# A change to a kernel

A Trainium2 kernel in raw Bass. Each change is traced through the code before it is run; then its result is given, and at the end why.

## The inputs

From the reference program:

~~~python
D_MODEL = 1024
BATCH = 1
SEQ = 256
DEPTH = 1
CHUNK = 64
HG_HEADS = 8
HG_DK = 64
HG_DV = 64
HG_WIDTH = HG_HEADS * HG_DK
CONV_WIDTH = 512
CONV_K = 3
N_BRANCH = 2
PEER_HEADS = 8
PEER_NKEYS = 128
PEER_N = PEER_NKEYS * PEER_NKEYS
PEER_QDIM = 256
PEER_HALF = PEER_QDIM // 2
PEER_TOPK = 16
PEER_BLOCK = 128
EPS = 1e-6
IN_SPLITS = [HG_WIDTH] * 4 + [CONV_WIDTH] * 3 + [N_BRANCH * D_MODEL]
IN_COLS = sum(IN_SPLITS)
DEPTH_2 = 2
HEAD_DIM = 64
SB_HEADS = 8
SB_WIDTH = SB_HEADS * HEAD_DIM
POOL_WINDOWS = (2, 4, 8, 16)
POOL_WIDTH = D_MODEL // 2
POOL_GROUP = POOL_WIDTH // len(POOL_WINDOWS)
EVEN_IN = 3 * SB_WIDTH + POOL_WIDTH
EVEN_MIX = SB_WIDTH + POOL_WIDTH
MOBA_HEADS = D_MODEL // HEAD_DIM
MOBA_WIDTH = MOBA_HEADS * HEAD_DIM
MOBA_BLOCK = 256
MOBA_TOPK = 3
MOBA_QCHUNK = 16
Q_BLOCK = 128
D_FF = 2816
N_EVEN = (DEPTH_2 + 1) // 2
N_ODD = DEPTH_2 // 2
RMS_EPS = 1e-6
_drawn_inputs = setup_inputs
def setup_inputs(seed=0):
    out = dict(first_inputs(seed))
    for name, value in second_inputs(seed + 1).items():
        if name != "x":
            out[name + "_2"] = value
    return out
def setup_inputs(seed=0):
    import zlib
    import numpy as np
    out = dict(_drawn_inputs(seed))
    spreads = {}
    factors = {'hg_lb_logits': 3.942, 'hg_out_norm_g': 3.575, 'norm_ffn_g': 2.842}
    for name, (base, spread) in spreads.items():
        noise = np.random.default_rng([zlib.crc32(name.encode()), seed]).standard_normal(out[name].shape)
        drawn = base * np.exp(spread * noise) if base else spread * noise
        out[name] = __import__('jax').numpy.asarray(drawn.astype(out[name].dtype))
    for name, factor in factors.items():
        out[name] = (out[name] * factor).astype(out[name].dtype)
    return out
~~~

## The kernel

This version passes the check below. Parts that the changes do not touch are left out, as marked.

~~~python
from contextlib import ExitStack
import numpy as np
import concourse.bass as bass
from concourse import mybir
from concourse.alu_op_type import AluOpType as ALU
STOP = None
ACT = mybir.ActivationFunctionType
AX_X = mybir.AxisListType.X
F32 = mybir.dt.float32
F32R = mybir.dt.float32r
U32 = mybir.dt.uint32
BF16 = mybir.dt.bfloat16
P = 128
T = 256
D = 1024
KT = D // P
TT = T // P
# ... lines 18 to 20 left out
NKEYS = 128
# ... lines 22 to 25 left out
D_FF = 2816
FT = D_FF // P
# ... lines 28 to 30 left out
RING = 4
# ... lines 32 to 39 left out
ENDS = {"mix": "w_out", "peer": "peer", "ffn0": "ffn0", "even": "even_out", "ffn1": "ffn1",
# ... lines 41 to 81 left out
SHUFFLED = {"even_in": 16, "qkv": 16}
EARLY, U_BUFFERS = 20, 4
EARLY_IN_CHOICE = 10
EARLY_AT = {7: 0, 10: 1, 12: 2, 15: 3}
EARLY_AT_END = 3
GATES_AT = 10
LOOP_STEPS = NKEYS - EARLY
# ... lines 89 to 91 left out
RAW, W_HI, W_LO = 0, RING * D, 2 * RING * D
H_HI = 3 * RING * D
H_LO = H_HI + KT * T
MID = H_LO + KT * T
COLS = MID + 5 * 2 * T
ONES = COLS + P
RSTD = ONES + 2 * P
# ... lines 99 to 109 left out
def stream_plan():
    names = [n for n, _ in STREAM]
    end = names.index(ENDS[STOP or "all"]) + 1
    first, at = {}, 0
    for name, n in STREAM[:end]:
        first[name] = at
# ... lines 116 to 119 left out
def ring_plan():
    first, at = stream_plan()
    if "peer" not in first:
        return first, at
    after = first["peer"] + 2 * NKEYS
# ... lines 125 to 136 left out
def build(nc, stream, x_in, cols_in, ones_in, keys_in, wpool_in, mixc_in, attc_in, out):
    first, NSLAB = ring_plan()
# ... lines 139 to 142 left out
    at = 0
    for name, n in (("w_in", 44), ("branch", 8), ("w_out", 8), ("wquery", 16), ("even_in", 16),
                    ("pooled", 4), ("even_out", 8), ("qkv", 24), ("w_o", 8)):
        if name in first or name == "pooled" and "even_in" in first:
            tile_at[name] = at
            at += n
    def source(n):
        if 8 <= n < 16:
            return n + 4 if n < MIX_V else n - 4
        i = n - first.get("qkv", NSLAB)
        if 0 <= i < V_SLABS:
            return n - i + 8 * (i % 2) + i // 2 + EARLY
        i = n - first.get("even_in", NSLAB)
        if 0 <= i < POOL_SLABS:
# ... lines 157 to 162 stand in the diff
            return first["peer"] + min(2 * (n - first["peer"] - LOOP_STEPS) + 2, 2 * NKEYS - 1)
        return n
    def second_slab(s):
# ... lines 166 to 173 stand in the diff
                return borrowed[j - tile_at[name]]
        return tile[:, 2 * (j % 2) + half, :]
    def pair_buf(c, tt):
        return tile[:, 2 * (c // 2 % 2) + tt, :]
    def reads(engine, j):
        return sum(r == engine for r in readers[:j + 1])
    with ExitStack() as ctx:
        def sb(name, at, shape, dt=F32):
            return nc.alloc_sbuf_tensor_at(name, [P] + shape, dt, offset=BASE + 4 * at)
        def sem(name):
            return ctx.enter_context(nc.semaphore(name))
        raw = sb("raw", RAW, [RING, D])
        w_hi = sb("w_hi", W_HI, [RING, D], F32R)
        w_lo = sb("w_lo", W_LO, [RING, D], F32R)
# ... lines 188 to 190 left out
        scaled = sb("scaled", MID, [2, 2 * T])
        hid = sb("hid", MID + 4 * T, [2, T])
# ... lines 193 to 196 left out
        ones, iota = lane[:, 0, :], lane[:, 1, :]
        rstd = sb("rstd", RSTD, [T])
# ... lines 199 to 211 left out
        A = ARENA + 6656
# ... lines 213 to 231 left out
        S = sb("S", A + 19520, [4, 4, P])
# ... lines 233 to 236 left out
        X = sb("X", ARENA + 2560, [2, 4, T])
        osq = sb("osq", ARENA + 4608, [4, T])
        final_rms = sb("final_rms", EYE + P, [TT])
        final_diag = sb("final_diag", A + 9232, [TT, P])
# ... lines 241 to 283 left out
        asp = sb("asp", A + 7232, [HEADS, 3 * P])
        win = sb("win", ARENA + 2560, [2, PAD + T])
        pooled = sb("pooled", ARENA + 4608, [4, T])
        bq = sb("bq", A, [KT, T])
        bk = sb("bk", A + 2048, [KT, T])
# ... lines 289 to 294 stand in the diff
        front = ctx.enter_context(nc.psum_tensor("front", [P, 2, 2 * T], F32))
# ... lines 296 to 301 stand in the diff
        lo_ready = sem("slab_lo_ready")
        slab_used = sem("slab_used")
        pool_done = sem("pool_products_done")
        tile_read = {"act": sem("tile_read_by_act"), "dve": sem("tile_read_by_dve")}
        x_landed = [sem(f"x_half{i}_landed") for i in range(2)]
# ... lines 307 to 322 left out
        token_diag_ready = sem("token_norm_diagonal_ready")
        token_spread = sem("token_norm_spread_over_features")
# ... lines 325 to 328 left out
        bank_done = sem("output_bank_done")
# ... lines 330 to 335 left out
        scaled_ready = sem("front_scaled")
        lows_out = sem("front_low_products_copied")
        parts_added = sem("front_parts_added")
        last_front = sem("last_expert_slab_of_loop_done")
        h32_ready = sem("norm_h32")
        nh_hi = sem("norm_h_hi")
        nh_lo = sem("norm_h_lo")
        gate_ready = sem("gate_ready")
        first_gates = sem("first_gate_scaled")
# ... lines 345 to 350 stand in the diff
        gained_by_act = sem("x_of_last_pairs_times_gain")
        forget_ready = sem("forget_ready")
        q_ready = sem("mixer_queries_scaled")
        logf_ready = sem("logf_ready")
        lb_diff = sem("lb_diff")
# ... lines 356 to 444 left out
        SUM_AT = {"mlp": tile[:, 0, :], "project": front[:, 0, 0:T]}
# ... lines 446 to 459 left out
        def _(sp):
# ... lines 461 to 469 left out
            def load(n):
                sp.wait_ge(slab_used if n < RING + PLAIN else lo_ready, n + 1 - RING)
                sp.dma_start(raw[:, n % RING, :], stream[source(n), :, :]).then_inc(landed[n % RING], 16)
            def steady(a, b, shift=0):
                with sp.Fori(a // RING, b // RING) as turn:
                    for s in range(RING):
                        sp.wait_ge(lo_ready, turn * RING + (s + 1 - RING))
                        sp.dma_start(raw[:, s, :], stream[bass.ds(turn * RING + (s + shift), 1), :, :]
                                     .rearrange("a p n -> (a p) n")).then_inc(landed[s], 16)
            def load_early(j):
                if j >= U_BUFFERS:
                    sp.wait_ge(early_used, j + 1 - U_BUFFERS)
                of = first["peer"] + 2 * (LOOP_STEPS + j) - 1
                sp.dma_start(early_u[:, j % U_BUFFERS, :], stream[of, :, :]).then_inc(early_landed[j % U_BUFFERS], 16)
            def bring_back(s):
                if s >= LOOP_STEPS + 4:
                    sp.wait_ge(hid_ready, s - 3)
                sp.dma_start(early_buf(s), early_dram[s - LOOP_STEPS, :, :]).then_inc(early_back[s % 4], 16)
            def store_early(j):
                if j + U_BUFFERS < EARLY:
                    load_early(j + U_BUFFERS)
                sp.wait_ge(early_ready, j + 1)
                sp.dma_start(early_dram[j, :, :], early_out[:, j % 2, :]).then_inc(early_stored[j % 2], 16)
# ... lines 493 to 496 left out
            sp.wait_ge(slab_used, first["branch"] + 1)
# ... lines 498 to 507 left out
            sp.wait_ge(pick_used, T)
            at = seconds_alone // RING * RING
            steady(first["peer"] + RING, at)
            for n in range(at, seconds_alone):
                load(n)
            for half in early_stored:
                sp.wait_ge(half, 8 * EARLY)
            for s in range(LOOP_STEPS, LOOP_STEPS + 4):
                bring_back(s)
            for s in range(LOOP_STEPS - 1, NKEYS):
                load(second_slab(s))
# ... lines 519 to 536 stand in the diff
                             (h32 if STOP is None else x)[:, k:k + 2, :]).then_inc(out_done, 16)
            sp.wait_ge(out_done, 16 * (KT // 2))
        @block.gpsimd
        def _(pool):
            for q in range(1, N_NORMS):
                if q == 2:
                    for n in range(first["wquery"] + RING, first["peer"] + RING):
                        pool.wait_ge(lo_ready, n)
                        pool.wait_ge(hi_ready, n + 1)
                        nc.gpsimd.tensor_tensor(w_lo[:, n % RING, :], raw[:, n % RING, :],
                                                w_hi[:, n % RING, :].bitcast(F32),
                                                ALU.subtract).then_inc(lo_ready, 1)
# ... lines 549 to 562 left out
        def _(act):
            own = [0]
            def link(ins):
                ins.then_inc(act_own, 1)
                own[0] += 1
                act.wait_ge(act_own, own[0])
            def split_hi(n, turn=None, per=0):
                if turn is None and n >= NSLAB:
                    return
                s = n % RING
                loads = n // RING + 1
                if turn is None:
                    act.wait_ge(landed[s], 16 * loads)
                    if n >= RING:
                        act.wait_ge(slab_used, n + 1 - RING)
                else:
                    act.wait_ge(landed[s], turn * (16 * per // RING) + 16 * loads)
                    act.wait_ge(slab_used, turn * per + (n + 1 - RING))
                nc.scalar.copy(w_hi[:, s, :], raw[:, s, :]).then_inc(hi_ready, 1)
# ... lines 582 to 611 left out
            def mlp(func, n0, steps, fronts_, done, after_first=None, split_two=True):
# ... lines 613 to 642 left out
                def last_step(s, n):
                    k = s % 2
                    act.wait_ge(slab_used, n + 1)
                    nc.scalar.copy(scaled[:, k, 0:T], fronts[:, 0, T:2 * T]).then_inc(lows_out, 1)
                    act.wait_ge(scaled_ready, done + s + 1)
                    nc.scalar.activation(scaled[:, k, 0:T], scaled[:, k, 0:T], func).then_inc(gate_ready, 1)
                    split_hi(n + RING)
                    act.wait_ge(hid_ready, done + s + 1)
                    nc.scalar.copy(mid_hi[:, k, :], hid[:, k, :]).then_inc(mid_hi_ready, 1)
                    split_hi(n + 1 + RING)
                    split_hi(n + 2 + RING)
                def first_step(n):
# ... lines 655 to 657 left out
                    act.wait_ge(first_gates, (done - NKEYS) // FT + 1)
                    nc.scalar.activation(scaled[:, k, 0:T], scaled[:, k, 0:T], func).then_inc(gate_ready, 1)
                    act.wait_ge(hid_ready, done + 1)
                    nc.scalar.copy(mid_hi[:, k, :], hid[:, k, :]).then_inc(mid_hi_ready, 1)
# ... lines 662 to 670 left out
                turns = 4 if fronts_ == 2 else 2
# ... lines 672 to 677 left out
                loops = (steps - begin - (1 if fronts_ == 2 else 2)) // turns
                with act.Fori(0, loops) as turn:
                    for c in range(turns):
                        step(begin + c, m + c * per_step, turn, turns)
                        split_hi(m + c * per_step + fronts_ + RING, turn, turns * per_step)
                for s in range(begin + loops * turns, steps):
                    m = n + (s - 1) * per_step
                    if fronts_ == 2 and s == steps - 1:
                        last_step(s, m)
                        continue
# ... lines 688 to 693 stand in the diff
            for half in range(2):
                act.wait_ge(x_landed[half], 16)
                for k in (4 * half, 4 * half + 1):
                    g = COL["norm_mix_g"] + k
                    nc.scalar.activation(h0[:, k, :], x[:, k, :], ACT.Copy, scale=cols[:, g:g + 1])\
                        .then_inc(h0_by["act"], 1)
                if half == 0:
# ... lines 701 to 704 left out
            for k in range(0, KT, 2):
                act.wait_ge(h32_ready, k // 2 + 1)
                nc.scalar.copy(h_hi[:, k:k + 2, :], h32[:, k:k + 2, :]).then_inc(nh_hi, 2)
# ... lines 708 to 710 left out
            for i in range(44):
# ... lines 712 to 725 left out
                else:
                    act.wait_ge(slab_used, n + i + 1)
# ... lines 728 to 762 left out
            if "peer" in first:
# ... lines 764 to 797 left out
                def gate_rows(t, b):
                    for c in range(1, 4):
                        to = pick_rows(b, 0)[:, c, :]
# ... lines 801 to 836 left out
            def turn_x():
                eps = cols[:, COL["eps"]:COL["eps"] + 1]
                nc.scalar.activation(token_rms[:, 0:1], eps, ACT.Sqrt)
                for tt in range(TT):
                    act.wait_ge(bank_done, 2 * tt + 1)
                    nc.scalar.copy(x_tokens[:, tt, 0:D // 2], banks[:, 2 * tt, :]).then_inc(x_tokens_by_act, 1)
# ... lines 843 to 856 left out
            done = NKEYS
            attc_loaded = False
            for kind, i in layer_stages():
# ... lines 860 to 866 left out
                else:
# ... lines 868 to 870 left out
                    split_hi(late)
                    if kind == "ffn":
                        split_hi(first[f"ffn{i}"] + RING)
                        split_hi(first[f"ffn{i}"] + 1 + RING)
                    root(q)
                if not attc_loaded:
                    attc_loaded = True
                    nc.scalar.dma_start(attc[:, :], attc_in).then_inc(attc_sem, 16)
# ... lines 879 to 885 stand in the diff
                    def ln_one_plus(g, steps):
                        of = slice(4 * g, 4 * g + 4)
                        for step in steps:
                            if step == 0:
                                act.wait_ge(z_read, 4 * g + 4)
                                link(nc.scalar.activation(asp[:, of, :], az[:, of, :], ACT.Abs))
                            elif step == 1:
                                link(nc.scalar.activation(asp[:, of, :], asp[:, of, :], ACT.Exp, scale=-1.0))
# ... lines 894 to 901 left out
                    for i in range(16):
                        if i == EVEN_V:
                            stick_exp(0)
                        act.wait_ge(slab_used, n + i + 1)
# ... lines 906 to 926 left out
                    for a in (4, 6):
                        act.wait_ge(tile_read["dve"], reads("dve", tile_at["pooled"] + a - 3))
                        nc.scalar.copy(y_hi[:, a:a + 2, :], y32[:, a:a + 2, :]).then_inc(y_hi_ready, 1)
# ... lines 930 to 1011 left out
        def _(dve):
            own = [0]
            def link(ins):
                ins.then_inc(dve_own, 1)
                own[0] += 1
                dve.wait_ge(dve_own, own[0])
            def split_lo(n, turn=None, per=0):
                if turn is None and n >= NSLAB:
                    return
                s = n % RING
                dve.wait_ge(hi_ready, n + 1 if turn is None else turn * per + (n + 1))
                nc.vector.tensor_tensor(w_lo[:, s, :], raw[:, s, :], w_hi[:, s, :].bitcast(F32),
                                        ALU.subtract).then_inc(lo_ready, 1)
            def col(name, i=0):
                return cols[:, COL[name] + i:COL[name] + i + 1]
            def add_squares(q):
                to = sq
# ... lines 1029 to 1047 left out
            def r_columns(count):
                dve.wait_ge(r_turned, count)
                to = banks[:, 3, 0:T:P] if count == 1 else front[:, 1, 0:T:P]
# ... lines 1051 to 1070 left out
            def mlp(n0, steps, fronts_, done, after_first=None, split_two=True):
                per_step = fronts_ + 1
                def step(s, n, turn=None, turns=0):
# ... lines 1074 to 1082 left out
                    if fronts_ == 2:
                        r = r.unsqueeze(1).broadcast_to([P, 2, T])
                        to = scaled[:, k, :].rearrange("p (a t) -> p a t", a=2)
# ... lines 1086 to 1137 left out
                def first_step(n):
                    k = 0
                    dve.wait_ge(slab_used, n + 2)
                    nc.vector.tensor_tensor(scaled[:, k, 0:T], fronts[:, k, 0:T], rstd[:, :], ALU.mult)\
                        .then_inc(first_gates, 1)
                    nc.vector.tensor_tensor(scaled[:, k, T:2 * T], fronts[:, k, T:2 * T], rstd[:, :], ALU.mult)\
                        .then_inc(scaled_ready, 1)
                    dve.wait_ge(scaled_ready, done + 1)
                    dve.wait_ge(gate_ready, done + 1)
                    nc.vector.tensor_tensor(hid[:, k, :], scaled[:, k, 0:T], scaled[:, k, T:2 * T], ALU.mult)\
                        .then_inc(hid_ready, 1)
                    if split_two:
                        split_lo(n + RING)
                    dve.wait_ge(mid_hi_ready, done + 1)
                    nc.vector.tensor_tensor(mid_lo[:, k, :], hid[:, k, :], mid_hi[:, k, :].bitcast(F32),
                                            ALU.subtract).then_inc(mid_lo_ready, 1)
# ... lines 1154 to 1162 left out
                turns = 4 if fronts_ == 2 else 2
# ... lines 1164 to 1169 left out
                loops = (steps - begin - (1 if fronts_ == 2 else 2)) // turns
                with dve.Fori(0, loops) as turn:
                    for c in range(turns):
                        step(begin + c, m + c * per_step, turn, turns)
                        split_lo(m + c * per_step + fronts_ + RING, turn, turns * per_step)
                for s in range(begin + loops * turns, steps):
                    m = n + (s - 1) * per_step
                    if fronts_ == 2 and s == steps - 1:
                        last_step(s, m)
                        continue
# ... lines 1180 to 1185 stand in the diff
                nc.vector.tensor_tensor(x[:, m, :], tile_buf(j), x[:, m, :], ALU.add)\
                    .then_inc(tile_read["dve"], 1)
            dve.sem_inc(lo_ready, PLAIN)
            dve.wait_ge(cols_landed, 16)
            for half in range(2):
                dve.wait_ge(x_landed[half], 16)
                for k in (4 * half + 2, 4 * half + 3):
                    nc.vector.tensor_scalar(h0[:, k, :], x[:, k, :], col("norm_mix_g", k), None, ALU.mult)\
                        .then_inc(h0_by["dve"], 1)
            link(nc.vector.tensor_tensor(lbw[:, 0, :], cols[:, COL["lb0"]:COL["lb0"] + 4],
# ... lines 1196 to 1198 left out
            nc.vector.tensor_tensor(lbw[:, 2, :], cols[:, COL["lb1"]:COL["lb1"] + 4], lbw[:, 0, :],
                                    ALU.subtract).then_inc(lb_diff, 1)
# ... lines 1201 to 1203 left out
            def h_low(k):
                dve.wait_ge(nh_hi, k + 2)
                nc.vector.tensor_tensor(h_lo[:, k:k + 2, :], h32[:, k:k + 2, :],
                                        h_hi[:, k:k + 2, :].bitcast(F32), ALU.subtract).then_inc(nh_lo, 2)
# ... lines 1208 to 1229 left out
            def level_prepare(l):
                m = seq[l]
                to = X[:, l % 2, :, :]
# ... lines 1233 to 1262 left out
            def level_operands(l):
                m = seq[l]
                dve.wait_ge(level_exp, l + 1)
                to = X[:, l % 2, :, :]
# ... lines 1267 to 1384 left out
            if "peer" in first:
# ... lines 1386 to 1520 left out
                for s in range(LOOP_STEPS, NKEYS):
                    dve.wait_ge(mid_hi_ready, s + 1)
                    nc.vector.tensor_tensor(mid_lo[:, s % 2, :], hid[:, s % 2, :], mid_hi[:, s % 2, :].bitcast(F32),
                                            ALU.subtract).then_inc(mid_lo_ready, 1)
# ... lines 1525 to 1529 left out
                dve.sem_inc(scaled_ready, EARLY)
                for tt in range(TT):
                    dve.wait_ge(bank_done, 2 * tt + 2)
# ... lines 1533 to 1547 left out
            done = NKEYS
            q = 2
            ys = 2
            banks_done = 4
            stages = list(layer_stages())
            def scale_residual():
                dve.wait_ge(token_spread, 1)
                for k in range(0, KT, 2):
                    ins = nc.vector.tensor_tensor(x[:, k:k + 2, :], x[:, k:k + 2, :],
                                                  tile[:, 2, :].unsqueeze(1).broadcast_to([P, 2, T]), ALU.mult)
                link(ins)
            for at, (kind, i) in enumerate(stages):
                inverse_rms(q, late, *([first[f"ffn{i}"] + RING + f for f in range(2)]
                                       if kind == "ffn" else []))
                q += 1
                if kind == "ffn":
                    if q == 3:
                        dve.wait_ge(token_roots, 1)
                        link(nc.vector.reciprocal(token_rms[:, :], token_rms[:, :]))
# ... lines 1567 to 1579 stand in the diff
                    if at + 1 < len(stages):
                        operand_lo(q, stage_gain(*stages[at + 1]))
                    banks_done += 4
                elif kind == "even":
                    dve.wait_ge(attc_sem, 32)
# ... lines 1585 to 1588 left out
                    def stick_L_of(g):
                        a, b = 4 * g, 4 * g + 4
                        dve.wait_ge(ln_ready, g + 1)
                        nc.vector.scalar_tensor_tensor(asp[:, a:b, :], az[:, a:b, :], 0.0, asp[:, a:b, :],
                                                       ALU.max, ALU.add).then_inc(stick_L, 1)
                    def stick_logs(g):
                        for h in range(4 * g, 4 * g + 4):
                            dve.wait_ge(later_done, h + 1)
                            nc.vector.tensor_tensor(az[:, h, :], banks[:, h % 4, 0:3 * P], az[:, h, :],
                                                    ALU.add).then_inc(stick_w, 1)
                    def window_means(g):
# ... lines 1600 to 1604 left out
                        for r in range(g + 1):
                            to = win[:, r % 2, :]
# ... lines 1607 to 1611 left out
                        nc.vector.tensor_tensor(pooled[:, g, :], src[:, PAD:], pu[:, g, PAD:],
                                                ALU.subtract).then_inc(pooled_ready, 1)
# ... lines 1614 to 1734 left out
            else:
                dve.sem_inc(result_ready, 4)
        @block.tensor
        def _(pe):
            def mm(out, lhsT, rhs, start, stop, **kw):
                return nc.tensor.matmul(out, lhsT, rhs, start=start, stop=stop, **kw)
            def wait_slab(n, turn=None, per=0):
                pe.wait_ge(lo_ready, n + 1 if turn is None else turn * per + (n + 1))
            def three(out, s, c, r_hi, r_lo, start, stop, **kw):
                hi, lo = w_hi[:, s, c:c + P], w_lo[:, s, c:c + P]
                mm(out, hi, r_hi, start, False, **kw)
                mm(out, hi, r_lo, False, False, **kw)
                return mm(out, lo, r_hi, False, stop, **kw)
            def free_tile(j):
# ... lines 1749 to 1753 left out
                    if name in first and 2 <= j - tile_at[name] < 4:
                        return
                    if name in first and 4 <= j - tile_at[name] < 6:
                        before = 4
# ... lines 1758 to 1767 stand in the diff
                return ins
            def project(name, i, n, hi, lo, lows=None, ks=range(KT), parts={}, sum_of=None):
                j = tile_at[name] + i
                free_tile(j)
                wait_slab(n)
                for k in ks:
                    if lows is not None:
# ... lines 1775 to 1783 left out
                ins.then_inc(slab_used, 1)
            def first_two(outs, n, q_, together):
                wait_slab(n + 1)
                for k in range(KT):
                    pe.wait_ge(nh_hi, 8 * q_ + k + 1)
                    for f, out in enumerate(outs):
                        s, c = (n + f) % RING, k * P
                        mm(out, w_hi[:, s, c:c + P], h_hi[:, k, :], k == 0 and not (f and together), False,
                           skip_group_check=True)
                        mm(out, w_lo[:, s, c:c + P], h_hi[:, k, :], False, False, skip_group_check=True)
                for f, out in enumerate(outs):
                    for k in range(KT):
                        if f == 0:
                            pe.wait_ge(nh_lo, 8 * q_ + k + 1)
                        ins = mm(out, w_hi[:, (n + f) % RING, k * P:(k + 1) * P], h_lo[:, k, :], False,
                                 k == KT - 1, skip_group_check=True)
                    ins.then_inc(slab_used, 1)
# ... lines 1801 to 1819 left out
            def norm(q):
                pe.wait_ge(sq_summed, q + 1)
                if q == 2:
                    mm(sum_at[q], ones, sq[:, 0, :], True, False, skip_group_check=True)
                    for tt in range(TT):
                        pe.wait_ge(eps_diag_ready, tt + 1)
                        ins = mm(sum_at[q][:, tt * P:(tt + 1) * P], ones, eps_diag[:, tt, :], False, tt == TT - 1,
                                 skip_group_check=True)
                    ins.then_inc(sums, 1)
                    return
                mm(sum_at[q], ones, sq[:, 0, :], True, True).then_inc(sums, 1)
            def turn_rstd(q):
# ... lines 1832 to 1834 left out
                to = banks[:, 3, :] if q < 2 else front[:, 1, :]
# ... lines 1836 to 1839 left out
            def mlp(n0, steps, fronts_, done, seeded, banks_done, q=None, more=0, late_sum=False):
# ... lines 1841 to 1850 left out
                def feed(s, n, turn=None, turns=0, sum_of=None, counted=True):
                    S0 = done + s
                    whole = fronts_ == 1 or s >= 2
                    if s >= 2 or turn is not None:
                        wait(turn, turns, scaled_ready, S0 - 1 if fronts_ == 1 else S0)
                    if q is not None and s == 0:
                        first_two([fronts[:, 0, f * T:(f + 1) * T] for f in range(2)], n, q, True)
                        return
                    for f in range(1 if late_sum and s == 2 else 0, fronts_):
                        wait_slab(n + f, turn, turns * per_step)
                        at = f if whole and fronts_ == 2 else s % 2
                        alone = f == 1 and s == steps - 1 and turn is None
                        if whole and not alone:
                            ins = wide(fronts[:, at, :], (n + f) % RING)
                        for k in range(0 if whole and not alone else KT):
                            ins = three(fronts[:, at, f * T:(f + 1) * T], (n + f) % RING, k * P,
                                        h_hi[:, k, :], h_lo[:, k, :], k == 0, k == KT - 1)
                            if sum_of is not None and f == 0 and k == 2:
                                norm(sum_of)
                        if counted:
                            ins.then_inc(slab_used, 1)
                        elif s == steps - 1:
                            ins.then_inc(last_front, 1)
                def drain(s, n, turn=None, turns=0, last=False, used=1):
                    S0 = done + s
                    wait(turn, turns, mid_lo_ready, S0 + 1)
                    wait_slab(n, turn, turns * per_step)
                    begin = s == 0 and not seeded and turn is None
                    for b in range(4 if seeded else 0):
                        a, c = [part[:, s % 2, b // 2 * P:(b // 2 + 1) * P] for part in (mid_hi, mid_lo)]
                        hi, lo = [part[:, n % RING, b % 2 * D // 2:(b % 2 + 1) * D // 2] for part in (w_hi, w_lo)]
                        mm(banks[:, b, :], a, hi, False, False, skip_group_check=True)
                        mm(banks[:, b, :], c, hi, False, False, skip_group_check=True)
                        ins = mm(banks[:, b, :], a, lo, False, False, skip_group_check=True)
                        if last:
                            ins.then_inc(bank_done, 1)
                    for m in range(0 if seeded else KT):
                        ins = three(acc[:, m, :], n % RING, m * P, mid_hi[:, s % 2, :], mid_lo[:, s % 2, :],
                                    begin and m % 2 == 0, False, skip_group_check=True)
                        if last and m % 2:
                            ins.then_inc(bank_done, 1)
                    if not last:
                        ins.then_inc(slab_used, used)
                    else:
                        pe.wait_ge(bank_done, banks_done + 4)
                        pe.sem_inc(slab_used, 1)
                feed(0, n0)
                n = n0 + fronts_
                turns = 4 if fronts_ == 2 else 2
# ... lines 1900 to 1904 left out
                if q == 2:
                    for tt in range(TT):
                        pe.wait_ge(token_diag_ready, tt + 1)
                        ins = mm(tile[:, 2, tt * P:(tt + 1) * P], ones, final_diag[:, tt, :], True, True)
                    ins.then_inc(token_spread, 1)
# ... lines 1910 to 1913 left out
                drain(0, n + fronts_, used=2 if late_sum or fronts_ == 1 else 1)
                n += per_step
                begin = 3
                if fronts_ == 1:
                    drain(1, n + fronts_)
                else:
                    feed(2, n)
                    drain(1, n + fronts_)
                m = n + (begin - 2) * per_step
                loops = (steps - begin - (1 if fronts_ == 2 else 2)) // turns
                with pe.Fori(0, loops) as turn:
                    for c in range(turns):
                        feed(begin + c, m + c * per_step, turn, turns)
                        drain(begin - 1 + c, m + c * per_step + fronts_, turn, turns)
                for s in range(begin + loops * turns, steps - (fronts_ == 1)):
                    m = n + (s - 2) * per_step
                    feed(s, m)
                    if fronts_ == 1 and s == steps - 2:
                        feed(s + 1, m + per_step, counted=False)
                    drain(s - 1, m + fronts_, used=2 if fronts_ == 1 and s == steps - 2 else 1)
                if fronts_ == 1:
# ... lines 1935 to 1940 stand in the diff
            def level_scores(l):
                if l >= 0:
                    pe.wait_ge(level_ready, l + 1)
                else:
# ... lines 1945 to 1971 left out
            for i in range(44):
                if i in (MIX_V, MIX_V + 2):
                    project_tokens("w_in", i, i - MIX_V, n + i, h_hi, h_lo)
                elif i < PLAIN:
                    free_tile(i)
                    pe.wait_ge(landed[i], 16)
# ... lines 1978 to 2020 left out
            if "peer" in first:
# ... lines 2022 to 2072 left out
                done = len(EARLY_AT) + EARLY_AT_END
# ... lines 2074 to 2097 left out
                def weights(b, c, k):
# ... lines 2099 to 2102 left out
                    mm(o, pick_rows(b, 0)[:, k, :], pick_rows(b, 1)[:, k, :], True, True).then_inc(pick_used, 1)
# ... lines 2104 to 2132 left out
                            ins.then_inc(x_turned, 1)
            done = NKEYS
            q = 2
            ys = 2
            for kind, i in layer_stages():
# ... lines 2138 to 2144 stand in the diff
                        pe.wait_ge(stick_L, g + 1)
                        for h in range(4 * g, 4 * g + 4):
                            if g == 0:
                                pe.wait_ge(z_read, 8)
                            else:
                                pe.wait_ge(stick_w, h - 3)
                            o = banks[:, h % 4, 0:3 * P]
                            mm(o, from_here, asp[:, h, :], True, True)
                            mm(o[:, P:2 * P], minus_ones, asp[:, h, 2 * P:3 * P], False, True,
                               skip_group_check=True).then_inc(later_done, 1)
                    def head_scores(pair):
# ... lines 2156 to 2158 left out
                        for part in range(2):
                            for h in (2 * pair, 2 * pair + 1):
# ... lines 2161 to 2165 left out
                                else:
                                    mm(banks[:, h % 4, T:T + P], k_[:, P:T], q_[:, P:T], False, False,
                                       skip_group_check=True)
                        if pair == 0:
                            pe.wait_ge(masks_16, 1)
                        for h in (2 * pair, 2 * pair + 1):
                            for at in (0, T):
                                ins = mm(banks[:, h % 4, at:at + P], eye_16[:, :], not_past_16[:, :], False, at == T,
                                         skip_group_check=True)
# ... lines 2175 to 2288 left out
def slabs(inputs):
# ... lines 2290 to 2300 left out
    def ffn(pre, layer):
        g = tiles(inputs[f"{pre}_gate_2"][layer])
        up = tiles(inputs[f"{pre}_up_2"][layer])
        down = inputs[f"{pre}_down_2"][layer].reshape(FT, P, D)
        body = np.stack([g[1:], up[1:], down[:-1]], 1).reshape(3 * (FT - 1), P, D)
        return [g[0:1], up[0:1], body, down[-1:]]
# ... lines 2307 to 2347 left out
~~~

## The check

Each version is built for the chip and then run in the instruction-level simulator with its race detector on. The run must end, and the outputs must be finite and agree with the reference within bounds. A version can fail by a data race, a semaphore race, a deadlock, NaN or inf, wrong values, a read of memory that it has not written, or a refusal by the build. The simulator fills memory that was never written with NaN and refuses most reads of bytes that still belong to an earlier tile. The race detector takes semaphore waits and drains, with what follows from them, as order. Queue order serves between TensorE's matmuls and transposes, except in the row-tile case below; on another engine it does not order a compute instruction's write after an earlier compute instruction's read, whatever the distance. It also counts as data races, when nothing orders them, two engines on one PSUM bank and 32-partition quadrant, reads included; two matmuls from different row tiles of one tiling mode into one bank and quadrant; and two Pool instructions in which different Q7 cores both read or both write the same 16 partitions, the cores being counted from each operand's start partition. A wait on an engine's compute instruction covers its earlier compute instructions. Most reads of SBUF or PSUM bytes last written under another tensor's name are refused, padding included.

## Change 1, to the kernel above

~~~diff
--- before.py
+++ after.py
@@ -157,6 +157,12 @@
             return n - i + 4 * (i % 2) + i // 2 + EARLY
         if POOL_SLABS <= i < 16:
             return n - i + (i + 4 if i < EVEN_V else i - 4) + EARLY
+        for f in range(4):
+            i = n - first.get(f"ffn{f}", NSLAB)
+            if 0 <= i < 2 * FT:
+                return n - i + (i if i < 2 else 3 * (i // 2) - 1 + i % 2) + EARLY
+            if 2 * FT <= i < 3 * FT:
+                return n - i + min(3 * (i - 2 * FT) + 4, 3 * FT - 1) + EARLY
         if n >= after_peer:
             return n + EARLY
         if n >= seconds_alone:
@@ -166,8 +172,8 @@
         return first["peer"] + LOOP_STEPS + s
     def slab_of(name, i):
         return first[name] + i
-    def wides(done):
-        return LOOP_STEPS + (done - NKEYS) // FT * (FT - 2)
+    def lows_before(i):
+        return LOOP_STEPS + i * (FT - 1)
     def tile_buf(j, half=0):
         for name in ("even_in", "qkv"):
             if name in first and 2 <= j - tile_at[name] < 4:
@@ -289,6 +295,7 @@
         bv = sb("bv", A + 4096, [TT, D])
         sc = sb("sc", A + 6144, [4, 3 * P])
         st = sb("st", A + 7680, [3, 4, 2])
+        mid_all = sb("mid_all", A, [FT, 2, T], F32R)
         pT = sb("pT", A + 17472, [ODD_HEADS, 3 * P])
         assert A + 17472 + ODD_HEADS * 3 * P <= X_AT
         acc = ctx.enter_context(nc.psum_tensor("acc", [P, KT, T], F32))
@@ -296,6 +303,19 @@
         tile = ctx.enter_context(nc.psum_tensor("tile", [P, 4, T], F32))
         banks = acc[:, :, :].rearrange("p (b a) t -> p b (a t)", b=4)
         fronts = front[:, :, :]
+        def step_banks(s):
+            return banks[:, 2:4, :] if s % 2 else banks[:, 0:2, :]
+        def out_pair(i, b, half):
+            at = slice(half * T, (half + 1) * T)
+            if b < 2:
+                return tile[:, half:4:2, :] if b == (i == 1) else front[:, :, at]
+            return banks[:, 2 * b - 4:2 * b - 2, at]
+        def out_bank(i, m):
+            b, j = m // 2, m % 2
+            if b < 2:
+                return (tile[:, 2 * j:2 * j + 2, :].rearrange("p a t -> p (a t)") if b == (i == 1)
+                        else front[:, j, :])
+            return banks[:, 2 * b - 4 + j, :]
         borrowed = {i: banks[:, i, 0:T] for i in (2, 3)}
         landed = [sem(f"slab_landed{i}") for i in range(RING)]
         hi_ready = sem("slab_hi_ready")
@@ -345,6 +365,7 @@
         hid_ready = sem("hid_ready")
         mid_hi_ready = sem("mid_hi_ready")
         mid_lo_ready = sem("mid_lo_ready")
+        lows_final = sem("second_matrix_low_halves_done")
         out_done = sem("out_done")
         final_diag_ready = sem("final_norm_diagonal_ready")
         final_spread = sem("final_norm_spread_over_features")
@@ -519,18 +540,25 @@
                 if s - 1 >= LOOP_STEPS + 4:
                     bring_back(s - 1)
             bring_back(NKEYS - 1)
+            def pattern(n, turns, at, steps, stride):
+                with sp.Fori(0, turns) as turn:
+                    for c in range(RING):
+                        sp.wait_ge(lo_ready, turn * RING + (n + c + 1 - RING))
+                        sp.dma_start(raw[:, (n + c) % RING, :],
+                                     stream[bass.ds(turn * stride + (at + EARLY + steps[c]), 1), :, :]
+                                     .rearrange("a p n -> (a p) n")).then_inc(landed[(n + c) % RING], 16)
             at = after_peer
-            for name in [x for x in SHUFFLED if x in first] + [None]:
-                end = NSLAB if name is None else first[name]
-                for n in range(at, min(-(-at // RING) * RING, end)):
+            for f in range(4):
+                n0 = first[f"ffn{f}"]
+                for n in range(at, n0 + 2):
                     load(n)
-                at = -(-at // RING) * RING
-                steady(at, end // RING * RING, EARLY)
-                at = end // RING * RING
-                stop = NSLAB if name is None else -(-(end + SHUFFLED[name]) // RING) * RING
-                for n in range(at, stop):
+                pattern(n0 + 2, (FT - 2) // 2, n0 + 2, (0, 1, 3, 4), 6)
+                for n in range(n0 + 2 * FT - 2, n0 + 2 * FT):
                     load(n)
-                at = stop
+                pattern(n0 + 2 * FT, (FT - 2) // 4, n0 + 4, (0, 3, 6, 9), 12)
+                at = n0 + 3 * FT - 2
+            for n in range(at, NSLAB):
+                load(n)
             for k in range(0, KT, 2):
                 sp.wait_ge(result_ready, k // 2 + 1)
                 sp.dma_start(out[:, k:k + 2, :],
@@ -688,6 +716,29 @@
                     step(s, m)
                     if fronts_ == 2 or s != steps - 2:
                         split_hi(m + fronts_ + RING)
+            def ffn(i, done):
+                def gate(s):
+                    k = s % 2
+                    nc.scalar.activation(scaled[:, k, 0:T], scaled[:, k, 0:T], ACT.Silu).then_inc(gate_ready, 1)
+                def mid(s):
+                    act.wait_ge(hid_ready, done + s + 1)
+                    nc.scalar.copy(mid_all[:, s, 0, :], hid[:, s % 2, :]).then_inc(mid_hi_ready, 1)
+                n0 = first[f"ffn{i}"]
+                act.wait_ge(first_gates, i + 1)
+                gate(0)
+                mid(0)
+                for s in range(1, FT):
+                    n = n0 + 2 * s
+                    split_hi(n + RING)
+                    act.wait_ge(slab_used, n + 2)
+                    nc.scalar.copy(scaled[:, s % 2, :].rearrange("p (a t) -> p a t", a=2),
+                                   step_banks(s)[:, :, T:2 * T]).then_inc(lows_out, 1)
+                    act.wait_ge(scaled_ready, done + s + 1)
+                    gate(s)
+                    split_hi(n + 1 + RING)
+                    mid(s)
+                for s in range(FT - 1):
+                    split_hi(n0 + 2 * FT + s + RING)
             act.sem_inc(hi_ready, PLAIN)
             act.wait_ge(cols_landed, 16)
             nc.scalar.activation(rstd[:, 0:1], cols[:, COL["eps"]:COL["eps"] + 1], ACT.Sqrt)
@@ -879,7 +930,7 @@
                     nc.scalar.dma_start(wpool[:, :, :], wpool_in).then_inc(attc_sem, 16)
                 q += 1
                 if kind == "ffn":
-                    mlp(ACT.Silu, first[f"ffn{i}"], FT, 2, done, split_two=False)
+                    ffn(i, done)
                     done += FT
                     late = first[f"ffn{i}"] + 3 * FT - 1 + RING
                 elif kind == "even":
@@ -1180,6 +1231,47 @@
                     step(s, m)
                     if fronts_ == 2 or s != steps - 2:
                         split_lo(m + fronts_ + RING)
+            def ffn(i, done, after_first):
+                def hidden(s):
+                    k = s % 2
+                    dve.wait_ge(gate_ready, done + s + 1)
+                    nc.vector.tensor_tensor(hid[:, k, :], scaled[:, k, 0:T], scaled[:, k, T:2 * T], ALU.mult)\
+                        .then_inc(hid_ready, 1)
+                def mid(s):
+                    dve.wait_ge(mid_hi_ready, done + s + 1)
+                    nc.vector.tensor_tensor(mid_all[:, s, 1, :], hid[:, s % 2, :], mid_all[:, s, 0, :].bitcast(F32),
+                                            ALU.subtract).then_inc(mid_lo_ready, 1)
+                n0 = first[f"ffn{i}"]
+                dve.wait_ge(slab_used, n0 + 2)
+                nc.vector.tensor_tensor(scaled[:, 0, 0:T], fronts[:, 0, 0:T], rstd[:, :], ALU.mult)\
+                    .then_inc(first_gates, 1)
+                nc.vector.tensor_tensor(scaled[:, 0, T:2 * T], fronts[:, 0, T:2 * T], rstd[:, :], ALU.mult)\
+                    .then_inc(scaled_ready, 1)
+                dve.wait_ge(scaled_ready, done + 1)
+                hidden(0)
+                mid(0)
+                if after_first:
+                    after_first()
+                r = rstd[:, :].unsqueeze(1).broadcast_to([P, 2, T])
+                for s in range(1, FT):
+                    n = n0 + 2 * s
+                    to = scaled[:, s % 2, :].rearrange("p (a t) -> p a t", a=2)
+                    dve.wait_ge(slab_used, n + 2)
+                    dve.wait_ge(lows_out, lows_before(i) + s)
+                    nc.vector.tensor_tensor(to, step_banks(s)[:, :, 0:T], to, ALU.add).then_inc(parts_added, 1)
+                    dve.wait_ge(parts_added, lows_before(i) + s)
+                    nc.vector.tensor_tensor(to, to, r, ALU.mult).then_inc(scaled_ready, 1)
+                    split_lo(n + RING)
+                    hidden(s)
+                    split_lo(n + 1 + RING)
+                    mid(s)
+                for s in range(FT - 2):
+                    split_lo(n0 + 2 * FT + s + RING)
+                dve.wait_ge(lows_final, i + 1)
+                for b in range(4):
+                    ins = nc.vector.scalar_tensor_tensor(x[:, 2 * b:2 * b + 2, :], out_pair(i, b, 1), 0.5,
+                                                         x[:, 2 * b:2 * b + 2, :], ALU.mult, ALU.add)
+                link(ins)
             def add_tile(name, m):
                 j = tile_at[name] + m
                 dve.wait_ge(slab_used, slab_of(name, m) + 1)
@@ -1567,13 +1659,13 @@
                         for tt in range(TT):
                             nc.vector.tensor_scalar(final_diag[:, tt, :], eye[:, :], token_rms[:, tt:tt + 1], None,
                                                     ALU.mult).then_inc(token_diag_ready, 1)
-                    mlp(first[f"ffn{i}"], FT, 2, done, scale_residual if q == 3 else None, False)
+                    ffn(i, done, scale_residual if q == 3 else None)
                     done += FT
                     late = first[f"ffn{i}"] + 3 * FT - 1 + RING
                     for b in range(4):
                         dve.wait_ge(bank_done, banks_done + b + 1)
                         nc.vector.scalar_tensor_tensor(x[:, 2 * b:2 * b + 2, :],
-                                                       acc[:, 2 * b:2 * b + 2, :], 0.5,
+                                                       out_pair(i, b, 0), 0.5,
                                                        x[:, 2 * b:2 * b + 2, :], ALU.mult, ALU.add)\
                             .then_inc(x_ready, 1)
                     split_lo(first[f"ffn{i}"] + 3 * FT - 2 + RING)
@@ -1758,10 +1850,12 @@
                 if j >= before:
                     r = readers[j - before]
                     pe.wait_ge(tile_read[r], reads(r, j - before))
-            def wide(bank, slot):
+            def wide(bank, slot, sum_of=None):
                 for k in range(KT):
                     mm(bank, w_hi[:, slot, k * P:(k + 1) * P], h_parts[:, :, k, :], k == 0, False,
                        skip_group_check=True)
+                    if sum_of is not None and k == 3:
+                        norm(sum_of)
                 for k in range(KT):
                     ins = mm(bank[:, 0:T], w_lo[:, slot, k * P:(k + 1) * P], h_hi[:, k, :], False, k == KT - 1,
                              skip_group_check=True)
@@ -1935,6 +2029,58 @@
                     drain(steps - 2, n + (steps - 3) * per_step + fronts_)
                 for s in range(steps - 1, steps + more):
                     drain(s, n0 + steps * per_step - 1 + (s - steps + 1), last=s == steps + more - 1)
+            def ffn(i, done, q, banks_done):
+                n0 = first[f"ffn{i}"]
+                def feed(s, n, turn=None, sum_of=None):
+                    if turn is not None:
+                        pe.wait_ge(scaled_ready, turn * 2 + (done + s - 1))
+                    elif s >= 3:
+                        pe.wait_ge(scaled_ready, done + s - 1)
+                    for f in range(2):
+                        wait_slab(n + f, turn, 4)
+                        wide(step_banks(s)[:, f, :], (n + f) % RING, None if f else sum_of).then_inc(slab_used, 1)
+                def drain(s):
+                    n = n0 + 2 * FT + s
+                    pe.wait_ge(mid_lo_ready, done + s + 1)
+                    wait_slab(n)
+                    for ms in (range(0, 6), range(6, KT)) if s == 0 else (range(KT),):
+                        for m in ms:
+                            if s == 0 and m in (4, 6):
+                                pe.wait_ge(parts_added, lows_before(i) + FT + m // 2 - 4)
+                            ins = mm(out_bank(i, m), w_hi[:, n % RING, m * P:(m + 1) * P], mid_all[:, s, :, :],
+                                     s == 0, False, skip_group_check=True)
+                        if s == FT - 2:
+                            ins.then_inc(lows_final, 1)
+                        for m in ms:
+                            ins = mm(out_bank(i, m)[:, 0:T], w_lo[:, n % RING, m * P:(m + 1) * P],
+                                     mid_all[:, s, 0, :], False, False, skip_group_check=True)
+                    ins.then_inc(slab_used, 1)
+                def last_drain(s):
+                    n = n0 + 2 * FT + s
+                    pe.wait_ge(mid_lo_ready, done + s + 1)
+                    wait_slab(n)
+                    for m in range(KT):
+                        ins = three(out_bank(i, m)[:, 0:T], n % RING, m * P, mid_all[:, s, 0, :], mid_all[:, s, 1, :],
+                                    False, False, skip_group_check=True)
+                        if m % 2:
+                            ins.then_inc(bank_done, 1)
+                    pe.wait_ge(bank_done, banks_done + 4)
+                    pe.sem_inc(slab_used, 1)
+                first_two([fronts[:, 0, f * T:(f + 1) * T] for f in range(2)], n0, q, True)
+                feed(1, n0 + 2, sum_of=q)
+                if q == 2:
+                    for tt in range(TT):
+                        pe.wait_ge(token_diag_ready, tt + 1)
+                        ins = mm(tile[:, 2, tt * P:(tt + 1) * P], ones, final_diag[:, tt, :], True, True)
+                    ins.then_inc(token_spread, 1)
+                feed(2, n0 + 4)
+                with pe.Fori(0, (FT - 4) // 2) as turn:
+                    for c in range(2):
+                        feed(3 + c, n0 + 6 + 2 * c, turn)
+                feed(FT - 1, n0 + 2 * FT - 2)
+                for s in range(FT - 1):
+                    drain(s)
+                last_drain(FT - 1)
             def head(ap, h, tt):
                 p = DH * (h % 2)
                 return ap[p:p + DH, h // 2, tt * P:(tt + 1) * P]
@@ -2138,7 +2284,7 @@
                 lows = 8 * q
                 q += 1
                 if kind == "ffn":
-                    mlp(first[f"ffn{i}"], FT, 2, done, False, 4 * (i + 1), q - 1, late_sum=True)
+                    ffn(i, done, q - 1, 4 * (i + 1))
                     done += FT
                 elif kind == "even":
                     def later_sums(g):
~~~

### Trace

1. The diff, in order.
- `source`: reorders ffn slabs, with 44 gate/up slabs first and then 22 down slabs.
- `lows_before(i)` replaces `wides`; it gives bases for `lows_out` and `parts_added`.
- `mid_all` is a new SBUF tensor at A, [22, 2, 256] F32R.
- `step_banks`, `out_pair`, `out_bank` map acc, tile and front banks.
- `lows_final` is a new semaphore.
- SP: `pattern` loops replace the `steady` loops after the peer part.
- ACT `ffn`: touches `scaled`, `mid_all`, `lows_out`, `gate_ready`, `mid_hi_ready`.
- DVE `ffn`: touches `hid`, `mid_all`, `parts_added`, and adds a new read of the low halves into `x`.
- DVE caller: `out_pair(i, b, 0)` replaces `acc`.
- PE: `wide` gains a norm; `ffn` has `feed`, `drain`, `last_drain`; the caller is switched.

2. Slab order. Does the new order match the stream? `ffn` in `slabs` stacks g0, u0, then (g, u, d) triples, then d21. So gate s sits at 3s-1, up s at 3s, down s at 3s+4, and d21 at 65. `3 * (i // 2) - 1 + i % 2` gives i=2: 2, i=3: 3, i=43: 63. The down formula gives 4 for s=0, 64 for s=20, and min(67, 65)=65 for s=21. All agree.

3. SP loops. `pattern(n0 + 2, 10, n0 + 2, (0, 1, 3, 4), 6)` covers n0+2..n0+41: turn 0 reads 2, 3, 5, 6 and turn 9 reads 56, 57, 59, 60, which are steps 19 and 20. Then come loads of n0+42 and n0+43. The down pattern has 5 turns and covers n0+44..n0+63 from 4, 7, 10, 13 up to 52..61. Loads resume at n0+64. Every load waits `lo_ready` for n+1-RING, as `load` does. Closed.

4. Split counts. Slab n0+5 is split before the stage by ACT (`split_hi(late)` and two more) and by DVE (`inverse_rms` arguments). ACT steps 1..21 split n0+6..n0+47, and the tail splits n0+48..n0+68. DVE does n0+6..n0+47, then 20 more to n0+67, then n0+68 in the caller. `late` is n0+69 on both engines. No gap or repeat appears.

5. Can the front section hang? PE `feed(1)` and `feed(2)` need slabs up to n0+5, which are ready, and no `scaled_ready`. At s=1 ACT's `split_hi(n0+6)` needs `slab_used` n0+3, given by `feed(1)`. `feed(3)` waits `scaled_ready` done+2, which step 1 gives. A middle `feed(11)` waits done+10, set by step 9. `feed(21)` waits done+20. The wait for s-2 protects the reused pair of banks. No cycle is visible.

6. Counter bases. Each ffn raises `lows_out` and `parts_added` 21 times, s=1..21. The base is 108 + 21i, so step s waits 108+21i+s. `drain(0)` waits 108+21i+20 before m=4, which writes banks 0 and 1, last read at step 20. It waits +21 before m=6, which writes banks 2 and 3, last read at step 21. ACT's low copy precedes `parts_added` through the `lows_out` wait. These reads are ordered before the drain writes.

7. `hid` and `scaled` reuse. May DVE overwrite `hid[:, k]` before its `mid(s-2)` read finished? DVE waits `gate_ready` for s, which ACT gives after `scaled_ready` for s, a DVE instruction later than `mid(s-2)`; a wait on it covers the earlier ones. ACT waited `hid_ready` of s-2 before rewriting `scaled[:, k]`. Closed.

8. `mid_all` runs from A to A+11264 and overlaps `final_diag` at A+9232, which lies in step 18's entry. PE reads `final_diag` before `feed(2)`, and step 18's write follows many feeds. `bq`, `bk` and `asp` are written anew by their own stages. Where `attc` lies is left out, so no conclusion is drawn. Each `mid_all[:, s]` half has its write before `mid_lo_ready`, on which `drain(s)` waits.

9. Output mapping. For i=0, b=0 is in tile and b=1 in front; b=2 is in banks 0 and 1, b=3 in banks 2 and 3. `tile[:, 2j:2j+2, :]` is one bank, as T fp32 values are 1 KiB and two make 2 KiB. The low half is columns T:2T, the high half 0:T. `s == 0` sets start for each of eight separate banks, so no group clears another. For i=1 the following ffn writes front bank 0 first; there b=0 is in front and is read before `x` pair 0 is released. That hazard closes.

10. The early read of the low halves. PE at s=20 (`FT - 2`) issues eight 512-column matmuls, the last with `.then_inc(lows_final, 1)`. Immediately after come `mm(out_bank(i, m)[:, 0:T], w_lo...)` for m=0..7, and then `last_drain(21)` writes `out_bank(i, m)[:, 0:T]` three times per m. DVE does `dve.wait_ge(lows_final, i + 1)` and reads `out_pair(i, b, 1)` for b=0..3. The bytes are disjoint, columns T:2T against 0:T. The banks are not: for m=0, i=0 the PE writes `tile[:, 0]` while DVE reads `tile[:, 1]`, both in one 2 KiB bank, all 128 partitions and so all quadrants.

11. Is there a wait that separates them? Between the increment and the w_lo matmuls PE has none. `last_drain` waits `mid_lo_ready` done+22, given by `mid(21)`, ahead of the DVE tail, and `lo_ready` n0+66, while DVE's tail splits to n0+67 before it waits `lows_final`. Neither covers DVE's four reads. On the other side DVE waits only `lows_final`, not `slab_used` n0+65 or `bank_done`. So the reads have no order against PE's 8 + 24 later writes in the same eight banks. The page "PSUM — Partial Sum Buffer" of the Trainium skill says that a TensorE write and a VectorE read on one bank and quadrant collide even on disjoint columns, and that nothing arbitrates.

12. Timing makes the overlap real. DVE's last `split_lo(n0+67)` depends on `split_hi(n0+67)`, which waits `slab_used` n0+64, set at the end of `drain(19)`. DVE can thus be waiting when `drain(20)` raises `lows_final`, and the w_lo matmuls follow at once.

13. Remaining places. The later half-0 reads wait `bank_done` for pair b, raised after each odd m of `last_drain`; a pair has its own two banks, so PE is then in other banks. VectorE takes one PSUM input and one SBUF input in the new operations, which is legal. The new 512-column moving operand fills exactly one bank.

14. Weighing. Slab order, counters and buffer reuse close. The read after `lows_final` is unordered against TensorE writes into the same banks, in every ffn, starting with the first. The forecast is that the race detector reports a PSUM bank conflict there; the values would otherwise have added up.

Verdict before the run: it fails with a data race (chance of passing: 4 in 100).

### Result

The version failed with a data race.

~~~text
PsumBankConflict: PSUM bank conflict (core 0): DVE READ(tile) and the earlier PE WRITE(tile) both use PSUM bank 6, partitions 0-31, and nothing orders them: the earlier instruction is PE instruction #6800 and engine DVE is only synchronized with PE instructions through #6789.
Prior Instruction I-11938 :  PE Matmult out=[dt.float32@tile_set:[[1024, 128], [1, 256]]] in=[dt.float32r@mid_all_137_set+10752:[[11264, 128], [1, 256]], dt.float32r@w_lo_51_set+1024:[[4096, 128], [1, 128]]] start_tensor_calc=False stop_tensor_calc=False tile_size=(128, 128) tile_position=(0, 0) 
Current Instruction I-5893 : DVE TensorScalarPtr wait:S[second_matrix_low_halves_done]>=1 out=[dt.float32@x_66_set:[[2048, 128], [1, 512]]] in=[dt.float32@tile_set+256:[[1024, 128], [512, 2], [1, 256]], 0.5, dt.float32@x_66_set:[[2048, 128], [1, 512]]] op0=AluOpType.mult reverse0=False op1=AluOpType.add reverse1=False apply_transpose=False is_tensor_scalar_addr=False is_scalar_tensor_tensor=True is_tensor_tensor_scan=False negate_second_output=False 
~~~

## Trying a fix

Steps 10 and 11 found it. The DVE read of `tile_set+256` waits only `second_matrix_low_halves_done`, covering PE through #6789; eight `w_lo` matmuls follow, then #6800 is the third matmul of `last_drain(21)`, at `mid_all` offset 10752 = 21 × 512. Each pair's read needs that pair's `bank_done`.

~~~diff
--- before.py
+++ after.py
@@ -366,5 +366,4 @@
         mid_hi_ready = sem("mid_hi_ready")
         mid_lo_ready = sem("mid_lo_ready")
-        lows_final = sem("second_matrix_low_halves_done")
         out_done = sem("out_done")
         final_diag_ready = sem("final_norm_diagonal_ready")
@@ -1268,6 +1267,6 @@
                 for s in range(FT - 2):
                     split_lo(n0 + 2 * FT + s + RING)
-                dve.wait_ge(lows_final, i + 1)
                 for b in range(4):
+                    dve.wait_ge(bank_done, 4 * (i + 1) + b + 1)
                     ins = nc.vector.scalar_tensor_tensor(x[:, 2 * b:2 * b + 2, :], out_pair(i, b, 1), 0.5,
                                                          x[:, 2 * b:2 * b + 2, :], ALU.mult, ALU.add)
@@ -2050,6 +2049,4 @@
                             ins = mm(out_bank(i, m), w_hi[:, n % RING, m * P:(m + 1) * P], mid_all[:, s, :, :],
                                      s == 0, False, skip_group_check=True)
-                        if s == FT - 2:
-                            ins.then_inc(lows_final, 1)
                         for m in ms:
                             ins = mm(out_bank(i, m)[:, 0:T], w_lo[:, n % RING, m * P:(m + 1) * P],
~~~

Each pair's low halves are read after PE's last write to that pair's two banks, while PE may work on other pairs. The counts 4(i+1)+b+1 match the caller's. `last_drain` needs slab n0+65, which DVE splits before these waits, so no cycle arises. The main risk is a later fault hidden by the first, such as `mid_all` overlapping data placed in left-out lines. Chance of passing: 80 in 100.

The patched version passed the check.

The pass confirms that waiting `bank_done` per pair removes the conflict; the patched version was not run on a chip. It cures the fault, and gives up part of the change: no low half is read before `last_drain` has finished its pair. "Each pair's read needs that pair's `bank_done`" is too strong: `last_drain` could instead wait for a read placed after the pair's w_lo matmuls.

## Why change 1 failed

The deciding rule comes from the check and the PSUM page of the Trainium skill: accesses of two engines to one bank and quadrant need an order even at disjoint columns, so final low halves do not make their bank free.

Before the change one VectorE read took each pair of `acc` whole, after that pair's `bank_done`, so PE had no more writes to it in that ffn.

On a chip. That page reports an error status and mostly wrong data for colliding reads when the accesses overlap. No chip run was made.

The trace in hindsight. Steps 10 and 11 decided it, and the runs bear them out.

Step 6 is false in "before m=4, which writes banks 0 and 1": `out_bank(i, 4)` is bank 0 alone and m=5 is bank 1. Likewise m=6 writes bank 2 and m=7 bank 3. The waits still come before both banks of each pair.

Step 14's "the values would otherwise have added up" was not run for the failing version; the patched version's values agree with the reference. Step 12's "makes the overlap real" goes beyond its own "can": the message reports a missing order, not an overlap in time. Step 8 rightly left open where `attc` lies; the patched version ran to the end with no bad read. No second fault showed.

To carry over. When a change lets VectorE or ScalarE read part of a PSUM bank early, check that the reader's wait covers the last earlier matmul into that bank in the quadrants read, and that later matmuls into any column of the bank in those quadrants are ordered after the read.
